# A change to a kernel

A Trainium2 kernel in Tile. Each change is traced through the code before it is run; then its result is given, and at the end why.

## The inputs

From the reference program:

~~~python
D_MODEL = 2048
BATCH = 1
SEQ = 512
DEPTH = 1
CHUNK = 64
MIX_WIDTH = D_MODEL
ATT_WIDTH = MIX_WIDTH // 2
HG_WIDTH = MIX_WIDTH - ATT_WIDTH
ATT_HEAD_DIM = 128
ATT_HEADS = ATT_WIDTH // ATT_HEAD_DIM
ATT_LEFT_CHUNKS = 8
ATT_BAND = ATT_LEFT_CHUNKS + 1
MAX_REL = 128
HG_EXPAND = 128
HG_HEADS = HG_WIDTH // HG_EXPAND
HG_KDIM = HG_EXPAND
HG_FDIM = HG_HEADS * HG_KDIM
HG_VDIM = HG_WIDTH // HG_HEADS
IN_SPLITS = (ATT_WIDTH, ATT_WIDTH, ATT_WIDTH, ATT_WIDTH, HG_FDIM, HG_FDIM, HG_WIDTH, HG_WIDTH)
IN_COLS = sum(IN_SPLITS)
EPS = 1e-6
MEM_LEN = 256
A_HEADS = 6
A_HEAD_DIM = 128
A_KV_RANK = 256
IDX_HEADS = 16
IDX_DIM = 64
TOPK_MAX = 256
Q_BLOCK = 128
B_HEADS = 12
B_KV_HEADS = 2
B_HEAD_DIM = 64
WINDOW = 128
BAND_BLOCK = 128
C_HEADS = 4
C_HEAD_DIM = 128
NUM_BUCKETS = 32
MAX_DISTANCE = 128
A_WIDTH = A_HEADS * A_HEAD_DIM
B_WIDTH = B_HEADS * B_HEAD_DIM
B_KV_WIDTH = B_KV_HEADS * B_HEAD_DIM
C_WIDTH = C_HEADS * C_HEAD_DIM
N_BRANCH = 3
IN_COLS_2 = sum(IN_SIZES)
def setup_inputs(seed=0):
    out = dict(first_inputs(seed))
    for name, value in second_inputs(seed + 1).items():
        if name != "x":
            out[name + "_2"] = value
    return out
def setup_inputs(seed=0):
    import zlib
    import numpy as np
    out = dict(_drawn_inputs(seed))
    spreads = {}
    factors = {'b_ada': 5.398,
     'q_norm_g': 8.0,
     'k_norm_g': 8.0,
     'rel_bias': 2.688,
     'lower_bounds': 2.795,
     'norm_g_2': 4.366,
     'kv_norm_g_2': 8.0,
     'idx_k_ln_g_2': 8.0,
     'idx_k_ln_b_2': 8.0,
     'q_norm_a_2': 8.0,
     'k_norm_a_2': 8.0,
     'q_norm_b_2': 8.0,
     'k_norm_b_2': 8.0,
     'sinks_b_2': 200.0,
     'mem_norm_g_2': 8.0,
     'q_norm_c_2': 8.0,
     'k_norm_c_2': 8.0,
     'gate_bias_2': 8.0}
    for name, (base, spread) in spreads.items():
        noise = np.random.default_rng([zlib.crc32(name.encode()), seed]).standard_normal(out[name].shape)
        drawn = base * np.exp(spread * noise) if base else spread * noise
        out[name] = __import__('jax').numpy.asarray(drawn.astype(out[name].dtype))
    for name, factor in factors.items():
        out[name] = (out[name] * factor).astype(out[name].dtype)
    return out
~~~

## The kernel

This version passes the check below. Parts that the changes do not touch are left out, as marked.

~~~python
from contextlib import ExitStack
import numpy as np
import concourse.bass as bass
import concourse.tile as tile
from concourse import mybir
from concourse._compat import with_exitstack
F32 = mybir.dt.float32
F32R = mybir.dt.float32r
U8 = mybir.dt.uint8
AF = mybir.ActivationFunctionType
ALU = mybir.AluOpType
PSUM = bass.MemoryType.PSUM
DRAM = bass.MemoryType.DRAM
P = 128
T = 512
KT = 16
NQ = T // P
MEM = 256
EPS = 1e-6
BIG = 1e30
HUGE = 3.0e38
TOPK = 128
LEVELS = (64, 32, 16, 8, 4, 2, 1)
V = {}
_n = 0
for _name, _w in (
    ("c", 16), ("norm_g", 16), ("b_scale", 16), ("b_shift", 16), ("b_gate", 16), ("q_norm_g", 1),
    ("k_norm_g", 1), ("hg_norm_g", 1), ("lb0", 8), ("lb1", 8), ("norm_g_2", 16), ("mem_norm_g", 16),
    ("q_norm_a", 1), ("k_norm_a", 1), ("q_norm_b", 1), ("k_norm_b", 1), ("q_norm_c", 1), ("k_norm_c", 1),
    ("kv_norm_g", 2), ("ln_g", 1), ("ln_b", 1), ("sinks", 12), ("gate_bias", 48),
):
    V[_name] = (_n, _w)
    _n += _w
NV = _n
HEADS = [(kind, h) for h in range(8) for kind in ("h", "a")]
N_SEQ = 6
OPS = ("B11", "T3", "T2", "T4", "T1", "B21", "B22")
def head_cols(kind, h):
    if kind == "a":
        return [0 + h * P, 1024 + h * P, 2048 + h * P, 3072 + h * P]
    return [5120 + h * P, 4096 + h * P, 6144 + h * P, 7168 + h * P]
PP = 4
LN19 = 43.749117
SW, SL, LW, SB, LB = 4, 4, 4, 4, 4
MORE, KK, GL = 2, 2, 5
ADD1, ADD2, ADD3 = ("dddd",) * 4, "dddd", "dddd"
def plan():
    heads = [("m", h) for h in range(4)] + [("k",)] + [("w", j) for j in range(6)] + [("d", h) for h in range(6)]
    out, n = [], 0
    for i, h in enumerate(heads):
        out.append(h)
        while n < GA + (24 - GA - GZ) * i // (len(heads) - 1) and i < len(heads) - 1:
            out.append(("g", n))
            n += 1
    return out + [("g", i) for i in range(n, 24)]
GA, GZ = 1, 3
PLAN = plan()
PAT, PAT2, XN, NP = [2, 2, 2, 2, 1, 2, 0, 2, 3, 4, 2, 2, 3, 5, 2, 4], 2, 2, 2
PM, EV, EK, ES, ET, EC = "g", "g", "v", "g", "g", "g"
RAW = 6
O_SLOTS = ("B11", "T1", "T2", "B21")
CO1, TMP1 = 9, 4
CO, TMP = 9, 4
@with_exitstack
def two_blocks_kernel(ctx: ExitStack, tc: tile.TileContext, a: dict, out: bass.AP, tap=None):
    nc = tc.nc
    tap = tap or (lambda *_: None)
    cp = ctx.enter_context(tc.tile_pool(name="const", bufs=1))
    hp = ctx.enter_context(tc.tile_pool(name="ops", bufs=1))
    wp = ctx.enter_context(tc.tile_pool(name="w", bufs=2))
    pg = ctx.enter_context(tc.tile_pool(name="pg", bufs=1, space=PSUM))
    ps = ctx.enter_context(tc.tile_pool(name="ps", bufs=2, space=PSUM))
    dp = ctx.enter_context(tc.tile_pool(name="dram", bufs=1, space=DRAM))
    nc.scalar.preload_act_table_set("natural_log_exp_and_others")
    vec = cp.tile([P, NV], F32, name="vec")
    nc.sync.dma_start(vec, a["vec"])
    con = cp.tile([P, 384], F32, name="con")
    nc.sync.dma_start(con, a["con"])
    ident, blk, tri = con[:, 0:128], con[:, 128:256], con[:, 256:384]
    ones = cp.tile([P, P], F32, name="ones")
    nc.vector.memset(ones, 1.0)
    one = ones[:, 0:1]
    eps = cp.tile([P, 1], F32, name="eps")
    nc.vector.memset(eps, EPS)
    def vc(name, i=0):
        o, w = V[name]
        return vec[:, o + i:o + i + 1]
    def vs(name):
        o, w = V[name]
        return vec[:, o:o + w]
    wk = [None]
    def wtile(name, shape=(P, T), tag=None, bufs=None, dtype=F32):
        return wk[0].tile(list(shape), dtype, name=name, tag=tag or name, bufs=bufs)
    n_co, n_tmp = [CO1], [TMP1]
    def small(name):
        return wtile(name, (P, NQ), bufs=3)
    def co():
        return wtile("co", bufs=n_co[0])
    def tmp(shape=(P, T)):
        return wtile("tmp", shape, bufs=n_tmp[0])
    def on(names, i):
        return nc.gpsimd if names[i % len(names)] == "g" else nc.vector
    def split(hi, lo, src, eng=None):
        nc.scalar.copy(hi, src)
        (eng or nc.vector).tensor_tensor(lo, src, hi.bitcast(F32), ALU.subtract)
    def load(src, n=1024):
        raw = wp.tile([P, n], F32, name="raw", tag="raw", bufs=RAW)
        nc.sync.dma_start(raw, src)
        return raw
    def wsplit(raw, nb, eng=None):
        parts = []
        for i in range(0, nb, LW):
            w = min(LW, nb - i) * P
            r = raw[:, i * P:i * P + w]
            hi = wp.tile([P, w], F32R, name="whi", tag="whi", bufs=SB)
            lo = wp.tile([P, w], F32R, name="wlo", tag="wlo", bufs=LB)
            for j in range(0, w, SW * P):
                c = slice(j, min(j + SW * P, w))
                nc.scalar.copy(hi[:, c], r[:, c])
            for j in range(0, w, SL * P):
                c = slice(j, min(j + SL * P, w))
                (eng or nc.vector).tensor_tensor(lo[:, c], r[:, c], hi.bitcast(F32)[:, c], ALU.subtract)
            parts += [(hi[:, k:k + P], lo[:, k:k + P]) for k in range(0, w, P)]
        return parts
    def load_split(src, nb, eng=None):
        return wsplit(load(src, nb * P), nb, eng)
    def mm3(o, wh, wl, xh, xl, start, stop, **kw):
        nc.tensor.matmul(o, wh, xh, start=start, stop=False, **kw)
        nc.tensor.matmul(o, wh, xl, start=False, stop=False, **kw)
        nc.tensor.matmul(o, wl, xh, start=False, stop=stop, **kw)
    def mm8(o, w, x, start, stop, **kw):
        n = len(w)
        for k in range(n):
            nc.tensor.matmul(o, w[k][0], x[k][0], start=start and k == 0, stop=False, **kw)
            nc.tensor.matmul(o, w[k][0], x[k][1], start=False, stop=False, **kw)
        for k in range(n):
            nc.tensor.matmul(o, w[k][1], x[k][0], start=False, stop=stop and k == n - 1, **kw)
    banks = ["g0", "g1", "g2"]
    def gtile(*shape):
        banks.append(banks.pop(0))
        return pg.tile([P, *shape], F32, name="g", tag=banks[-1])
    def gemm(src, X, n=T):
        o = gtile(n)
        for u in range(2):
            mm8(o, load_split(src[u], 8), X[8 * u:8 * u + 8], u == 0, u == 1)
        return o
    def new_ops(names=OPS, slots=None):
        return {n: tuple(hp.tile([P, 8, 256], F32R, name=f"{n}{p}", tag=f"{s}{p}") for p in "hl")
                for n, s in zip(names, slots or names)}
    def prod(w, op, o=None):
        first = o is None
        if first:
            o = gtile(256)
        mm8(o, w, [tuple(x[:, k] for x in op) for k in range(8)], first, True, skip_group_check=not first)
        return o
    def pair(src, ops, adds="pppp"):
        r11, r21, r22, r12 = load(src[0, 0]), load(src[1, 0]), load(src[1, 1]), load(src[0, 1])
        c1, c2 = co(), co()
        c1a, c1b, c2a, c2b = c1[:, :256], c1[:, 256:], c2[:, :256], c2[:, 256:]
        eng = [nc.gpsimd if e == "p" else nc.vector for e in adds]
        s1 = wp.tile([P, 1024], F32, name="raw", tag="raw", bufs=RAW)
        eng[0].tensor_tensor(s1, r21, r22, ALU.add)
        g = prod(wsplit(r11, 8), ops["B11"])
        nc.scalar.copy(c1a, g)
        eng[1].tensor_tensor(r21, r11, r21, ALU.subtract)
        g5 = prod(wsplit(s1, 8), ops["T1"])
        nc.scalar.copy(c2b, g5)
        eng[2].tensor_tensor(r11, s1, r11, ALU.subtract)
        prod(wsplit(r11, 8), ops["T2"], g)
        nc.scalar.copy(c1b, g)
# ... lines 171 to 173 left out
        nc.vector.tensor_tensor(c2b, g, c2b, ALU.add)
        eng[3].tensor_tensor(r12, r12, r11, ALU.subtract)
        prod(wsplit(r12, 8), ops["B22"], g5)
        nc.vector.tensor_tensor(c1b, g5, c1b, ALU.add)
# ... lines 178 to 181 left out
    def single(src, ops):
        c = co()
        g3 = gtile(256)
        for u, (n0, n1) in enumerate((("B11", "T1"), ("B21", "B22"))):
            w = load_split(src[u], 8)
            g = prod(w, ops[n0])
            for k in range(8):
                mm3(g3, *w[k], ops[n1][0][:, k], ops[n1][1][:, k], u == k == 0, u == 1 and k == 7)
            if u == 0:
                nc.scalar.copy(c[:, :256], g)
# ... lines 192 to 194 left out
    def newton_rstd(pm, n, y, t):
        nc.scalar.activation(t, pm, AF.Ln, bias=eps, scale=1.0 / n)
        nc.scalar.activation(y, t, AF.Exp, scale=-0.5)
        nc.scalar.activation(t, y, AF.Square)
        nc.vector.scalar_tensor_tensor(t, pm, n * EPS, t, ALU.add, ALU.mult)
        nc.vector.scalar_tensor_tensor(y, t, 3.0 * n, y, ALU.subtract, ALU.mult)
    def gscaled(name, col, f):
        g = cp.tile([P, col.shape[1]], F32, name=name)
        nc.vector.tensor_scalar(g, col, f, None, ALU.mult)
        return g
    def head_norm(src, mat, n, g, o, w=T):
        sq = tmp()
        nc.scalar.activation(sq[:, :w], src, AF.Square)
        pm = ps.tile([P, T], F32, name="pm", tag="t")
        nc.tensor.matmul(pm[:, :w], mat, sq[:, :w], start=True, stop=True)
        y = wtile("rs", bufs=1)
        newton_rstd(pm[:, :w], n, y[:, :w], sq[:, :w])
        nc.vector.scalar_tensor_tensor(o, src, g, y[:, :w], ALU.mult, ALU.mult)
    def sigmoid(src, o, nbias=None):
        if nbias is None:
            nc.scalar.activation(o, src, AF.Exp, scale=-1.0)
        else:
            nc.scalar.activation(o, src, AF.Exp, scale=-1.0, bias=nbias)
        nc.vector.tensor_scalar(o, o, 1e19, None, ALU.min)
        nc.scalar.activation(o, o, AF.Ln, bias=one)
        nc.scalar.activation(o, o, AF.Exp, scale=-1.0)
    def silu(x):
        s = tmp()
        sigmoid(x, s)
        nc.vector.tensor_tensor(x, x, s, ALU.mult)
    def to_tokens(src, o, n=NQ):
        pt = ps.tile([P, n, P], F32, name="pt", tag="t")
        for i in range(n):
            nc.tensor.transpose(pt[:, i], src[:, i * P:(i + 1) * P], ident)
        nc.scalar.copy(o, pt)
    def softmax_pv(*args, **kw):
        vtok, po, rows = args[2:5]
        pv(softmax(*args[:2], *args[5:], **kw), vtok, po, rows, args[5])
    def softmax(qT, kT, spans, strip=None, masks=None, nsink=None, sink=None):
# ... lines 234 to 243 left out
        for grp in groups:
            sb = ps.tile([P, T], F32, name="s", tag="s")
            pp = wtile("pp", bufs=PP)
            for i, o in grp:
                s = sb[:, o:o + ws[i]]
                pi[i] = pp[:, o:o + ws[i]]
                one = slice(i, i + 1)
                nc.tensor.matmul(s, qT[:, i * P:(i + 1) * P], kT[:, spans[i][0]:spans[i][1]], start=True, stop=True)
                if strip is None:
                    nc.vector.tensor_reduce(nm[:, one], s, mybir.AxisListType.X, ALU.max, negate=True)
                    nc.scalar.activation(pi[i], s, AF.Exp, bias=nm[:, one], accum_out=sm[:, one])
                    continue
# ... lines 256 to 267 left out
        for i in order:
            nc.vector.tensor_scalar(pi[i], pi[i], sm[:, i:i + 1], None, ALU.mult)
        return [(i, pi[i], ws[i]) for i in order]
    def pv(probs, vtok, po, rows, spans):
        for i, p, w in probs:
            nb = w // P
            pt = ps.tile([P, nb, P], F32, name="pt", tag="t")
            for j in range(nb):
                nc.tensor.transpose(pt[:, j], p[:, j * P:(j + 1) * P], ident)
            pT = tmp((P, nb, P))
            nc.scalar.copy(pT, pt)
            for j in range(nb):
                nc.tensor.matmul(po[rows, i * P:(i + 1) * P], vtok(spans[i][0] // P + j), pT[:, j],
                                 start=j == 0, stop=j == nb - 1)
    full = [(0, (i + 1) * P) for i in range(NQ)]
    band = [(max(i - 1, 0) * P, (i + 1) * P) for i in range(NQ)]
    allmem = [(0, MEM)] * NQ
    every = slice(0, P)
    g_q1 = gscaled("g_q1", vs("q_norm_g"), -0.5 / P * P ** -0.5)
    g_k1 = gscaled("g_k1", vs("k_norm_g"), -0.5 / P)
    g_hg = gscaled("g_hg", vs("hg_norm_g"), -0.5 / P)
    g_mem = gscaled("g_mem", vs("mem_norm_g"), -0.5 / 2048)
    g_x = gscaled("g_x", vs("norm_g"), -0.5 / 2048)
    g_x2 = gscaled("g_x2", vs("norm_g_2"), -0.5 / 2048)
    g_qa = gscaled("g_qa", vs("q_norm_a"), -0.5 / P * P ** -0.5)
    g_ka = gscaled("g_ka", vs("k_norm_a"), -0.5 / P)
    g_qb = gscaled("g_qb", vs("q_norm_b"), -0.5 / 64 * 64 ** -0.5)
    g_kb = gscaled("g_kb", vs("k_norm_b"), -0.5 / 64)
    g_qc = gscaled("g_qc", vs("q_norm_c"), -0.5 / P * P ** -0.5)
    g_kc = gscaled("g_kc", vs("k_norm_c"), -0.5 / P)
    g_kv = gscaled("g_kv", vs("kv_norm_g"), -0.5 / 256)
    g_ln = gscaled("g_ln", vs("ln_g"), -0.5 / 64)
    nsink = gscaled("nsink", vs("sinks"), -1.0)
    ngate = gscaled("ngate", vs("gate_bias"), -1.0)
    lb = cp.tile([P, 8], F32, name="lb")
    lb1 = cp.tile([P, 8], F32, name="lb1")
    lbt = cp.tile([P, 8], F32, name="lbt")
    nc.vector.tensor_tensor(lbt, vs("lb0"), vs("lb1"), ALU.max)
    nc.vector.tensor_tensor(lb, vs("lb0"), lbt, ALU.subtract)
    nc.vector.tensor_tensor(lb1, vs("lb1"), lbt, ALU.subtract)
    nc.scalar.activation(lb, lb, AF.Exp)
    nc.scalar.activation(lb1, lb1, AF.Exp)
    nc.vector.tensor_tensor(lbt, lb, lb1, ALU.add)
    nc.vector.reciprocal(lbt, lbt)
    nc.vector.tensor_tensor(lb, lb, lbt, ALU.mult)
    nc.vector.tensor_scalar(lb1, lb, -1.0, 1.0, ALU.mult, ALU.add)
    llb1 = cp.tile([P, 8], F32, name="llb1")
    nc.vector.tensor_scalar(llb1, lb1, 1e-37, None, ALU.max)
    nc.scalar.activation(llb1, llb1, AF.Ln)
    cs = cp.tile([P, 16], F32, name="cs")
    sigmoid(vs("c"), cs)
    nc.vector.tensor_tensor(cs, cs, vs("c"), ALU.mult)
    mod_a = cp.tile([P, KT], F32, name="mod_a")
    mod_s = cp.tile([P, KT], F32, name="mod_s")
    gate = cp.tile([P, KT], F32, name="gate")
    def mod_group(i, done, bank=False):
        acc = ps.tile([P, T], F32, name="macc_p", tag="t") if bank else wtile("macc", bufs=1)
        for u in range(8):
            w = load(a["w_ada"][i, u])
            for j in range(2):
                kin = 2 * u + j
                w_, c = w[:, j * T:(j + 1) * T], cs[:, kin:kin + 1]
                if kin == 0:
                    nc.vector.tensor_scalar(acc, w_, c, None, ALU.mult)
                else:
                    nc.vector.scalar_tensor_tensor(acc, w_, c, acc, ALU.mult, ALU.add)
            if u < 7:
                yield
        if bank:
            t = wtile("macc", bufs=1)
            nc.scalar.copy(t, acc)
            acc = t
        pm = ps.tile([P, 4], F32, name="pm4", tag="t")
        for j in range(4):
            nc.tensor.matmul(pm[:, j:j + 1], acc[:, j * P:(j + 1) * P], ones[:, 0:1], start=True, stop=True)
        done(pm)
        yield
    def gates():
        for i in range(4):
            c = slice(4 * i, 4 * i + 4)
            yield from mod_group(8 + i, lambda pm: nc.vector.tensor_tensor(gate[:, c], pm, vs("b_gate")[:, c], ALU.add))
    kc_d = dp.tile([4, P, MEM], F32, name="kc_d")
    vc_d = dp.tile([P, 2, 512], F32, name="vc_d")
    ka_d = dp.tile([6, P, T], F32, name="ka_d")
    va_d = dp.tile([6, P, T], F32, name="va_d")
    y_d = dp.tile([8, P, 2 * T], F32, name="y_d")
    x1_d = dp.tile([KT, P, T], F32, name="x1_d")
    o_d = dp.tile([8, P, 2 * T], F32, name="o_d")
    g_d = dp.tile([48, P, T], F32, name="g_d")
    n_w = [0]
    with tc.tile_pool(name="start", bufs=1) as wk[0]:
        mr = [hp.tile([P, 8, MEM], F32, name="mr", tag=f"T4{p}") for p in "hl"]
        for i in range(2):
            nc.sync.dma_start(mr[i], a["mem"][i])
        X = [wtile("x", tag=f"x{kt}") for kt in range(KT)]
        xrs = wtile("rs")
        bank = []
        def mem_path():
            pm = ps.tile([P, T], F32, name="pm", tag="t")
            for i in range(8):
                sq = wtile("sq", bufs=2)
                nc.scalar.activation(sq, mr[i // 4][:, i % 4 * 2:i % 4 * 2 + 2].rearrange("p a b -> p (a b)"), AF.Square)
                for j in range(2):
                    kt = 2 * i + j
                    nc.tensor.matmul(pm[:, :MEM], ones, sq[:, j * MEM:(j + 1) * MEM], start=kt == 0, stop=kt == 15)
            mrs = wtile("mrs", (P, MEM))
            sq = wtile("sq", bufs=2)
            newton_rstd(pm[:, :MEM], 2048, mrs, sq[:, :MEM])
            mt = [tuple(hp.tile([P, 8, MEM], F32R, name="mn", tag=f"{n}{p}") for p in "hl") for n in ("T3", "T2")]
            M = []
            for kt in range(KT):
# ... lines 379 to 381 left out
                m = tuple(x[:, kt % 8] for x in mt[kt // 8])
                split(m[0], m[1], t[:, :MEM])
                M.append(m)
            for h in range(4):
                g = gtile(MEM)
                for u in range(2):
                    for k, w in enumerate(load_split(a["w_mem_k"][h, u], 8, on(EK, u))):
                        kt = u * 8 + k
                        mm3(g, *w, *M[kt], kt == 0, kt == 15)
                    if u == 0:
                        yield
                kc, sq = wtile("kc", (P, MEM), tag="mrs"), wtile("sq", bufs=2)
                nc.scalar.activation(sq[:, :MEM], g, AF.Square)
                pm = ps.tile([P, T], F32, name="pm", tag="t")
                nc.tensor.matmul(pm[:, :MEM], ones, sq[:, :MEM], start=True, stop=True)
                newton_rstd(pm[:, :MEM], P, kc, sq[:, :MEM])
                nc.vector.scalar_tensor_tensor(kc, g, g_kc, kc, ALU.mult, ALU.mult)
# ... lines 399 to 401 left out
            for u in range(8):
                raw = load(a["w_mem_v"][u])
                for k in range(2):
                    kt = 2 * u + k
                    wh, wl = (wp.tile([P, T], F32R, name=n, tag=n, bufs=k) for n, k in (("whi", SB), ("wlo", LB)))
                    split(wh, wl, raw[:, k * T:(k + 1) * T], on(EV, k))
                    for j in range(2):
                        mh, ml = (m[:, j * P:(j + 1) * P] for m in M[kt])
                        mm3(gv[j], mh, ml, wh, wl, kt == 0, kt == 15)
                if u < 7:
                    yield
# ... lines 413 to 417 left out
        def x_norm():
            pm = ps.tile([P, T], F32, name="pm", tag="o", bufs=1)
            for kt in range(KT):
                nc.sync.dma_start(X[kt], a["xT"][kt])
                sq = wtile("t3", bufs=2)
                nc.scalar.activation(sq, X[kt], AF.Square)
                nc.tensor.matmul(pm, ones, sq, start=kt == 0, stop=kt == 15)
                if kt % 2:
                    yield
            newton_rstd(pm, 2048, xrs, wtile("t3", bufs=2))
        def put(n, j, src):
            split(ops[n][0][:, j], ops[n][1][:, j], src)
        def prep(kt):
            c = slice(kt, kt + 1)
            x = X[kt]
            ready.append(kt)
            on(PM, kt % 2).tensor_tensor(x, x, xrs, ALU.mult)
            nc.scalar.activation(x, x, AF.Identity, bias=mod_s[:, c], scale=mod_a[:, c])
            if kt < 8:
                put("B11", kt, x[:, :256])
                t = wtile("sq", bufs=2)[:, :256]
                on(ET, 0).tensor_tensor(t, x[:, 256:], x[:, :256], ALU.subtract)
                put("T1", kt, t)
        def mods(n0, n1):
            for i in range(n0, n1):
                def done(pm):
                    c = slice(2 * i, 2 * i + 2)
                    nc.vector.scalar_tensor_tensor(mod_a[:, c], pm[:, 0:2], 1.0, vs("b_scale")[:, c], ALU.add, ALU.add)
                    nc.vector.tensor_tensor(mod_a[:, c], mod_a[:, c], g_x[:, c], ALU.mult)
                    nc.vector.tensor_tensor(mod_s[:, c], pm[:, 2:4], vs("b_shift")[:, c], ALU.add)
                    todo.extend((2 * i, 2 * i + 1))
                yield from mod_group(i, done, True)
        def columns(kt):
            assert kt in ready
            x, j = X[kt], kt % 8
            if kt < 8:
                t = wtile("t3", (P, 2, 256), dtype=F32R, bufs=2)
                split(t[:, 0], t[:, 1], x[:, 256:])
                act = (tuple(x[:, j] for x in ops["B11"]), (t[:, 0], t[:, 1]))
            else:
                put("B21", j, x[:, :256])
                put("B22", j, x[:, 256:])
                t = wtile("t2", (P, 3, 256), tag="t3", bufs=2)
                on(EC, 0).tensor_tensor(t[:, 0], x[:, 256:], X[j][:, 256:], ALU.subtract)
                on(EC, 1).tensor_tensor(t[:, 1], t[:, 0], X[j][:, :256], ALU.add)
                on(EC, 2).tensor_tensor(t[:, 2], x[:, :256], t[:, 1], ALU.subtract)
                put("T3", j, t[:, 0])
                put("T2", j, t[:, 1])
                put("T4", j, t[:, 2])
                act = tuple(tuple(x[:, j] for x in ops[n]) for n in ("B21", "B22"))
            for n, w in enumerate(load_split(a["w_seq"][kt], N_SEQ, on(ES, kt // 4))):
                for h in range(2):
                    mm3(bank[n][:, h], *w, *act[h], kt == h == 0, kt == 15 and h == 1)
        ops = new_ops(("B11", "T1", "B21", "B22"))
        todo, ready = [], []
        mem, mod, xn = mem_path(), mods(0, 8), x_norm()
        def preps(n):
            for _ in range(n):
                if todo:
                    prep(todo.pop(0))
# ... lines 478 to 487 left out
        bank += [ps.tile([P, 2, 256], F32, name="s", tag="s") for _ in range(2)]
        bank += [ps.tile([P, 2, 256], F32, name="po", tag="o", bufs=1)]
# ... lines 490 to 494 left out
    with tc.tile_pool(name="heads", bufs=1) as wk[0]:
# ... lines 496 to 498 left out
        AT = wtile("AT")
        nc.gpsimd.memset(AT, 0.0)
        c_seq = []
        for n in range(N_SEQ):
            t = co()
            nc.scalar.copy(t, bank[n].rearrange("p a b -> p (a b)"))
            c_seq.append(t)
        def next_pair():
            if c_seq:
                return c_seq.pop(0), c_seq.pop(0)
            n_w[0] += 1
            return pair(a["w_in"][n_w[0] - 1], ops, ADD1[n_w[0] % 4])
        def half_of(d, i):
            return d[i // 2, :, i % 2 * T:i % 2 * T + T]
        def emit_y(o, z, dst):
            nc.vector.tensor_tensor(z, o, z, ALU.mult)
            nc.sync.dma_start(dst, z)
        def att_head(h, dst):
            strip = wtile("strip")
            nc.sync.dma_start(strip, a["strip1"][h])
            q, k = next_pair()
            head_norm(q, ones, P, g_q1, q)
            head_norm(k, ones, P, g_k1, k)
            probs = softmax(q, k, full, strip)
            yield
            v, z = next_pair()
            vt = wtile("vt", (P, NQ, P))
            to_tokens(v, vt)
            silu(z)
            po = ps.tile([P, T], F32, name="po", tag="o", bufs=1)
            pv(probs, lambda j: vt[:, j], po, every, full)
            emit_y(po, z, dst)
            tap(f"att{h}", z)
            yield
        def half2(t, m):
            return t.rearrange("p (n m) -> p n m", m=m)
        def hg_head(h, dst):
            c = slice(h, h + 1)
            b = wtile("b")
            k, q = next_pair()
            e, s = tmp(), wtile("rs", bufs=1)
            nc.scalar.activation(e, k, AF.Exp, scale=-1.0)
            nc.vector.tensor_scalar(e, e, 1e19, None, ALU.min)
            nc.scalar.activation(s, e, AF.Ln, bias=one)
            nc.vector.scalar_tensor_tensor(k, k, -LN19, s, ALU.max, ALU.add)
            nc.scalar.activation(s, s, AF.Exp, scale=-1.0)
            nc.scalar.activation(s, s, AF.Ln, scale=lb1[:, c], bias=lb[:, c])
            for i in range(NQ):
                t = slice(i * P, (i + 1) * P)
                nc.vector.tensor_tensor_scan(b[:, t], ones, s[:, t], 0.0, ALU.mult, ALU.add)
            kb = wtile("kb")
            nc.vector.scalar_tensor_tensor(kb, k, llb1[:, c], b, ALU.subtract, ALU.add)
            nc.scalar.activation(k, k, AF.Exp, scale=-1.0, bias=llb1[:, c])
            silu(q)
            for lv, m in enumerate(LEVELS):
                n = T // (2 * m)
                half = lambda t: t.rearrange("p (n two m) -> p n two m", two=2, m=m)
                bv, kv, qv = half(b), half(kb), half(q)
                ref = bv[:, :, 0, m - 1:m].to_broadcast([P, n, m])
                D = tmp()
                E = half(D)
                nc.gpsimd.tensor_tensor(E[:, :, 0], ref, kv[:, :, 0], ALU.subtract)
                nc.vector.tensor_tensor(E[:, :, 1], bv[:, :, 1], ref, ALU.subtract)
                nc.scalar.activation(D, D, AF.Exp)
                nc.vector.tensor_tensor(E[:, :, 1], E[:, :, 1], qv[:, :, 1], ALU.mult)
                pl = ps.tile([P, 256], F32, name="pl", tag="s")
                for i in range(NQ):
                    x = D[:, i * P:(i + 1) * P]
                    nc.tensor.matmul(pl[:, i * 64:(i + 1) * 64], x, half(x)[:, :, 1], start=True, stop=True)
                blocks = lambda t: t.rearrange("p (a n) m -> p a n m", a=NQ)
                mask = half2(lmask[:, lv * 64:(lv + 1) * 64], m)[:, None].to_broadcast([P, NQ, 64 // m, m])
                nc.vector.copy_predicated(blocks(half(AT)[:, :, 1]), mask, blocks(half2(pl, m)))
            pl = ps.tile([P, T], F32, name="pl", tag="s")
            for i in range(NQ):
                t = slice(i * P, (i + 1) * P)
                nc.tensor.matmul(pl[:, t], k[:, t], q[:, t], start=True, stop=True)
            nc.vector.copy_predicated(AT.rearrange("p (a n) -> p a n", a=NQ),
                                      lmask[:, 7 * 64:][:, None].to_broadcast([P, NQ, P]),
                                      pl.rearrange("p (a n) -> p a n", a=NQ))
            yield
            v, z = next_pair()
            vt = wtile("vt", (P, NQ, P))
            to_tokens(v, vt)
            b3 = b.rearrange("p (n m) -> p n m", m=P)
            kd = tmp((P, 3, P))
            nc.gpsimd.tensor_tensor(kd, b3[:, :3, P - 1:P].to_broadcast([P, 3, P]),
                                    kb.rearrange("p (n m) -> p n m", m=P)[:, :3], ALU.subtract)
            nc.scalar.activation(kd, kd, AF.Exp)
            kt_ = tmp((P, 3, P))
            to_tokens(kd.rearrange("p n m -> p (n m)"), kt_, 3)
            nc.scalar.activation(b, b, AF.Exp)
            nc.vector.tensor_tensor(q[:, P:], q[:, P:], b[:, P:], ALU.mult)
            pu = ps.tile([P, 3, P], F32, name="pu", tag="s")
            for i in range(3):
                nc.tensor.matmul(pu[:, i], kt_[:, i], vt[:, i], start=True, stop=True)
            S = tmp((P, 3, P))
            nc.vector.tensor_copy(S[:, 0], pu[:, 0])
            for i in (1, 2):
                nc.vector.scalar_tensor_tensor(S[:, i], S[:, i - 1], b[:, i * P + P - 1:i * P + P], pu[:, i],
                                               ALU.mult, ALU.add)
            po = ps.tile([P, T], F32, name="po", tag="o", bufs=1)
            for i in range(NQ):
                t = slice(i * P, (i + 1) * P)
                nc.tensor.matmul(po[:, t], vt[:, i], AT[:, t], start=True, stop=i == 0)
                if i:
                    nc.tensor.matmul(po[:, t], S[:, i - 1], q[:, t], start=False, stop=True)
            silu(z)
            head_norm(po, ones, P, g_hg, v)
            emit_y(v, z, dst)
            tap(f"hg{h}", z)
            yield
        gates_rest = mod = gates()
        for h in range(8):
            two = hg_head(h, half_of(y_d, 2 * h)), att_head(h, half_of(y_d, 2 * h + 1))
            for part in range(4):
                next(two[part % 2])
                if h >= 6:
                    next(mod)
    R2 = ctx.enter_context(tc.tile_pool(name="r2", bufs=1)).tile([P, T], F32, name="R2")
    with tc.tile_pool(name="out1", bufs=1) as wk[0]:
        slots = ("T4", "T1", "B21", "B22")
        Y = []
        def rows_of_y(n0, n1):
            for i in range(n0, n1):
                if i % 2 == 0:
                    yh[0] = [hp.tile([P, 4, T], F32R, name="y", tag=f"{slots[i // 2]}{p}") for p in "hl"]
                t = load(y_d[i])
                for k in range(2):
                    part = tuple(x[:, i % 2 * 2 + k] for x in yh[0])
                    split(*part, t[:, k * T:(k + 1) * T])
                    Y.append(part)
        yh = [None]
        rows_of_y(0, 7)
# ... lines 632 to 635 left out
        for i, k1 in ((0, 14), (1, 12)):
# ... lines 637 to 644 left out
            for kt in range(k1):
                mm3(g, *w[kt], *Y[kt], kt == 0, False)
            started.append((g, w, raw, k1))
        rows_of_y(7, 8)
        def y_gemm(i):
            if i > 1:
                return gemm(a["w_out"][i], Y)
            g, w, raw, k1 = started[i]
            if raw is not None:
                w += wsplit(raw[:, 4 * P:], 4)
            for kt in range(k1, KT):
                mm3(g, *w[kt], *Y[kt], False, kt == 15)
            return g
        ops = new_ops(OPS[:3])
        X = [None] * KT
        sacc = wtile("sacc")
        for i in range(KT):
# ... lines 662 to 673 left out
            if i == 0:
                nc.gpsimd.tensor_copy(sacc, sq)
            else:
                nc.gpsimd.tensor_tensor(sacc, sacc, sq, ALU.add)
            nc.scalar.activation(x, x, AF.Copy, scale=g_x2[:, n:n + 1])
            if n < 8:
                split(ops["B11"][0][:, n], ops["B11"][1][:, n], x[:, :256])
                nc.vector.tensor_tensor(x[:, 256:], x[:, 256:], x[:, :256], ALU.subtract)
            else:
                j = n - 8
                t = wtile("t3", (P, 2, 256))
                nc.vector.tensor_tensor(t[:, 0], x[:, 256:], X[j][:, 256:], ALU.subtract)
                nc.gpsimd.tensor_tensor(t[:, 1], t[:, 0], X[j][:, :256], ALU.subtract)
                split(ops["T2"][0][:, j], ops["T2"][1][:, j], t[:, 0])
                split(ops["T3"][0][:, j], ops["T3"][1][:, j], t[:, 1])
                nc.gpsimd.tensor_tensor(X[j][:, :256], x[:, :256], t[:, 0], ALU.subtract)
        pm = ps.tile([P, T], F32, name="pm", tag="t")
        nc.tensor.matmul(pm, ones, sacc, start=True, stop=True)
        newton_rstd(pm, 2048, R2, sacc)
        ops.update(new_ops(OPS[3:]))
        for n, f in (("T4", lambda j: X[j][:, :256]), ("T1", lambda j: X[j][:, 256:]),
                     ("B21", lambda j: X[j + 8][:, :256]), ("B22", lambda j: X[j + 8][:, 256:])):
            for j in range(8):
                split(ops[n][0][:, j], ops[n][1][:, j], f(j))
    n_w[0], n_co[0], n_tmp[0] = 0, CO, TMP
    with tc.tile_pool(name="branches", bufs=1) as wk[0]:
        def pair2():
            n_w[0] += 1
            c = pair(a["w_in_2"][n_w[0] - 1], ops, ADD2)
            for t in c:
                nc.vector.tensor_tensor(t, t, R2, ALU.mult)
            return c
        ikw = single(a["w_ikw"], ops)
        nc.vector.tensor_tensor(ikw, ikw, R2, ALU.mult)
        piw = ps.tile([P, NQ, P], F32, name="pt", tag="t")
        for i in range(NQ):
            nc.tensor.transpose(piw[:, i], ikw[:, i * P:(i + 1) * P], ident)
        iw = wtile("iw", (P, NQ, 16))
        nc.vector.tensor_scalar(iw, piw[:, :, 0:16], 16 ** -0.5 * 64 ** -0.5, None, ALU.mult)
        pm = ps.tile([P, T], F32, name="pm", tag="t")
        nc.tensor.matmul(pm, blk, ikw, start=True, stop=True)
        ik = wtile("kk", bufs=KK)
        top = slice(64, P)
        nc.vector.scalar_tensor_tensor(ikw[top], pm[top], -1.0 / 64, ikw[top], ALU.mult, ALU.add)
        head_norm(ikw, blk, 64, g_ln, ik)
        nc.vector.tensor_scalar(ik[top], ik[top], vc("ln_b")[top], None, ALU.add)
        nc.sync.dma_start(ik[0:64], ik[top])
        ckv = pair2()
        pm = ps.tile([P, T], F32, name="pm", tag="t")
        for i in range(2):
            sq = tmp()
            nc.scalar.activation(sq, ckv[i], AF.Square)
            nc.tensor.matmul(pm, ones, sq, start=i == 0, stop=i == 1)
        y = wtile("rs", bufs=1)
        newton_rstd(pm, 256, y, tmp())
        C = []
        for i in range(2):
            nc.vector.scalar_tensor_tensor(ckv[i], ckv[i], g_kv[:, i:i + 1], y, ALU.mult, ALU.mult)
            ch, cl = (wtile("pp", bufs=PP, dtype=F32R) for _ in range(2))
            split(ch, cl, ckv[i])
            C.append((ch, cl))
        def kv_up(u0, u1):
            for u in range(u0, u1):
                w = load_split(a["w_kv"][u], 4)
                for j in range(2):
                    g = gtile(T)
                    for kt in range(2):
                        mm3(g, *w[2 * j + kt], *C[kt], kt == 0, kt == 1)
                    if u < 3:
                        k = wtile("kk", bufs=KK)
                        head_norm(g, ones, P, g_ka, k)
                        nc.sync.dma_start(ka_d[2 * u + j], k)
                    else:
                        v, vt = tmp(), wtile("vt", (P, NQ, P))
                        nc.scalar.copy(v, g)
                        to_tokens(v, vt)
                        nc.sync.dma_start(va_d[2 * u - 6 + j], vt.rearrange("p a b -> p (a b)"))
        sels = [None] + [wtile(f"sel{i}", (P, (i + 1) * P)) for i in range(1, NQ)]
        for h2 in range(8):
            if h2 % 2 == 0:
                iqs = pair2()
            if h2 < 6:
                kv_up(h2, h2 + 1)
            iq = iqs[h2 % 2]
            for h in (2 * h2, 2 * h2 + 1):
                r = slice(64 * (h % 2), 64 * (h % 2) + 64)
                for i in range(1, NQ):
                    w = (i + 1) * P
                    sc = sels[i]
                    s = ps.tile([P, T], F32, name="s", tag="s")
                    nc.tensor.matmul(s[:, :w], iq[r, i * P:(i + 1) * P], ik[r, :w], start=True, stop=True)
                    p = tmp()
                    nc.scalar.activation(p[:, :w], s[:, :w], AF.Relu)
                    if h == 0:
                        nc.vector.tensor_scalar(sc, p[:, :w], iw[:, i, 0:1], None, ALU.mult)
                    else:
                        nc.vector.scalar_tensor_tensor(sc, p[:, :w], iw[:, i, h:h + 1], sc, ALU.mult, ALU.add)
        def choose():
            for i in range(1, NQ):
                sc = sels[i]
                nc.vector.tensor_tensor(sc[:, i * P:], sc[:, i * P:], tri, ALU.min)
                tap(f"score{i}", sc)
                m8 = wtile("m8", (P, 8), bufs=2)
                for r in range(TOPK // 8):
                    tc.keep_in_program_order(nc.vector.max(m8, sc))
                    nc.vector.match_replace(sc, m8, sc, -HUGE)
                    yield
                nc.vector.tensor_scalar(sc, sc, -2.9e38, -BIG, ALU.is_gt, ALU.mult)
        rounds = choose()
        def more(n):
            for _ in range(n):
                next(rounds, None)
        def mem_head(h):
            kv = wtile("strip")
            nc.sync.dma_start(kv[:, :MEM], kc_d[h])
            nc.sync.dma_start(kv[:, MEM:].rearrange("p (a b) -> p a b", a=2), vc_d[:, :, h * P:(h + 1) * P])
            q, z = pair2()
            head_norm(q, ones, P, g_qc, q)
            silu(z)
            po = ps.tile([P, T], F32, name="po", tag="o", bufs=1)
            softmax_pv(q, kv[:, :MEM], lambda j: kv[:, MEM + j * P:MEM + (j + 1) * P], po, every, allmem)
            emit_y(po, z, half_of(o_d, h))
        kvb = []
        def window_kv():
            v_, z = pair2()
            k, vt = wtile("kk", bufs=KK), wtile("vt", (P, NQ, P))
            head_norm(v_, blk, 64, g_kb, k)
            to_tokens(z, vt)
            kvb.extend((k, vt))
        def window_heads(j):
            k, vt = kvb
            q, z = pair2()
            head_norm(q, blk, 64, g_qb, q)
            silu(z)
            po = ps.tile([P, T], F32, name="po", tag="o", bufs=1)
            strip = wtile("strip", (P, 2, 256))
            nc.sync.dma_start(strip, a["strip_b"][j])
            for g in range(2):
                r = slice(64 * g, 64 * g + 64)
                hd = j + 6 * g
                softmax_pv(q[r], k[r], lambda i: vt[:, i, r], po, r, band, strip[:, g],
                           nsink=nsink[:, hd:hd + 1], sink=vc("sinks", hd))
            emit_y(po, z, half_of(o_d, 4 + j))
        def chosen_head(h):
            more(99)
            k, vt, strip = wtile("kk", bufs=KK), wtile("vt", (P, NQ, P)), wtile("strip")
            nc.sync.dma_start(k, ka_d[h])
            nc.sync.dma_start(vt.rearrange("p a b -> p (a b)"), va_d[h])
            nc.sync.dma_start(strip, a["strip_a"][h])
            q, z = pair2()
            head_norm(q, ones, P, g_qa, q)
            silu(z)
            po = ps.tile([P, T], F32, name="po", tag="o", bufs=1)
            softmax_pv(q, k, lambda j: vt[:, j], po, every, full, strip, masks=sels)
            emit_y(po, z, half_of(o_d, 10 + h))
        def branch_gates(i):
            for j, t in enumerate(pair2()):
                n = 2 * i + j
                sigmoid(t, t, ngate[:, n:n + 1])
                nc.sync.dma_start(g_d[n], t)
# ... lines 834 to 837 left out
    with tc.tile_pool(name="tail", bufs=1) as wk[0]:
        O = []
        def rows_of_o(i):
            if i % 2 == 0:
                yh[0] = [hp.tile([P, 4, T], F32R, name="y", tag=f"{O_SLOTS[i // 2]}{p}") for p in "hl"]
            t = load(o_d[i])
            for k in range(2):
                part = tuple(x[:, i % 2 * 2 + k] for x in yh[0])
                split(*part, t[:, k * T:(k + 1) * T])
                O.append(part)
        ops = new_ops(OPS[4:], ("T3", "B22", "T4"))
        G = [None] * KT
        put = lambda n, j, src: split(ops[n][0][:, j], ops[n][1][:, j], src)
        for i in range(KT):
            n = i // 2 + 8 * (i % 2)
# ... lines 853 to 867 left out
            for bi, (k0, k1) in enumerate(((0, 4), (4, 10), (10, 16))):
                if bi == 1:
                    o = ps.tile([P, T], F32, name="s", tag="s")
                else:
                    o = gtile(T)
                for kt in range(k0, k1):
                    mm3(o, *wu[kt], *O[kt], kt == k0, kt == k1 - 1)
                d = m if bi == 0 else gs[bi]
                nc.vector.tensor_tensor(d, o, gs[bi], ALU.mult)
                if bi:
                    nc.gpsimd.tensor_tensor(m, m, d, ALU.add)
            if n < 8:
                t = wtile("t1", (P, 256))
                nc.gpsimd.tensor_tensor(t, m[:, 256:], m[:, :256], ALU.subtract)
                put("T1", n, t)
            else:
                j, f = n - 8, G[n - 8]
                put("B21", j, m[:, :256])
                put("B22", j, m[:, 256:])
                nc.gpsimd.tensor_tensor(f[:, 256:], m[:, 256:], f[:, 256:], ALU.subtract)
                nc.gpsimd.tensor_tensor(m[:, 256:], f[:, 256:], f[:, :256], ALU.add)
                nc.gpsimd.tensor_tensor(m[:, :256], m[:, :256], m[:, 256:], ALU.subtract)
        ops.update(new_ops(OPS[:4], O_SLOTS))
        for n, f in (("B11", lambda j: G[j][:, :256]), ("T3", lambda j: G[j][:, 256:]),
# ... lines 892 to 902 left out
def _chunks(w):
    k, n = w.shape
    w = w.reshape(k // 1024, 8, P, n // P, P).transpose(3, 0, 2, 1, 4)
    return np.ascontiguousarray(w).reshape(n // P, k // 1024, P, 1024)
def _units(w, n_k, per):
    n = w.shape[1] // P
    w = w.reshape(n_k, P, n // per, per, P).transpose(2, 1, 3, 0, 4)
    return np.ascontiguousarray(w).reshape(n // per, P, per * n_k * P)
def _cols(v):
    return v.reshape(-1, P).T
def _bucket(n):
    n = np.maximum(n, 0)
    nf = np.maximum(n, 1).astype(np.float32)
    large = 16 + (np.log(nf / np.float32(16)) / np.float32(np.log(8.0)) * np.float32(16)).astype(np.int32)
    return np.where(n < 16, n, np.minimum(large, 31))
def _arrays(i):
# ... lines 919 to 924 left out
    parts = {
# ... lines 926 to 928 left out
        "hg_norm_g": _cols(i["hg_norm_g"][0]), "lb0": _cols(i["lower_bounds"][0]),
        "lb1": _cols(i["lower_bounds"][1]), "norm_g_2": _cols(i["norm_g_2"][0]),
        "mem_norm_g": _cols(i["mem_norm_g_2"][0]), "q_norm_a": _cols(i["q_norm_a_2"][0]),
        "k_norm_a": _cols(i["k_norm_a_2"][0]), "q_norm_b": _cols(rep(i["q_norm_b_2"][0])),
# ... lines 933 to 974 left out
    at = {
        "m": lambda h: [cut(4688 + h * P, P), cut(5200 + h * P, P)], "k": lambda: [cut(3664, 256)],
        "w": lambda j: [bq[j], bg[j]], "d": lambda h: [cut(h * P, P), cut(2128 + h * P, P)],
        "g": lambda i: [cut(5712 + i * 256, 256)],
    }
# ... lines 980 to 1000 left out
def kernel(**inputs):
# ... lines 1002 to 1005 left out
    aps = {
        k[3:-5]: nc.dram_tensor(k, v.shape, mybir.dt.from_np(v.dtype), kind="ExternalInput").ap()
        for k, v in arrays.items()
    }
    out = nc.dram_tensor("out_0_dram", (2048, T), F32, kind="ExternalOutput").ap()
    with tile.TileContext(nc, schedule_with_timeline_sim=True) as tc:
        two_blocks_kernel(tc, aps, out)
    r = run_bass_kernel_spmd(nc, [arrays], core_ids=[0])
    return np.ascontiguousarray(r.results[0]["out_0_dram"].T)[None]
~~~

## The check

Each version is built for the chip and then run in the instruction-level simulator with its race detector on. The run must end, and the outputs must be finite and agree with the reference within bounds. A version can fail by a data race, a semaphore race, a deadlock, NaN or inf, wrong values, a read of memory that it has not written, or a refusal by the build. The simulator fills memory that was never written with NaN and refuses most reads of bytes that still belong to an earlier tile. Tile gives a tile its slot at its first write; tiles of one tag take their slots in the order in which the code first writes them, while other ready work may be reordered; a deadlock over slots is found when the kernel is built.

## Change 1, to the kernel above

~~~diff
--- before.py
+++ after.py
@@ -39,7 +39,7 @@
     if kind == "a":
         return [0 + h * P, 1024 + h * P, 2048 + h * P, 3072 + h * P]
     return [5120 + h * P, 4096 + h * P, 6144 + h * P, 7168 + h * P]
-PP = 4
+PP = 3
 LN19 = 43.749117
 SW, SL, LW, SB, LB = 4, 4, 4, 4, 4
 MORE, KK, GL = 2, 2, 5
@@ -59,7 +59,7 @@
 PM, EV, EK, ES, ET, EC = "g", "g", "v", "g", "g", "g"
 RAW = 6
 O_SLOTS = ("B11", "T1", "T2", "B21")
-CO1, TMP1 = 9, 4
+CO1, TMP1 = 10, 4
 CO, TMP = 9, 4
 @with_exitstack
 def two_blocks_kernel(ctx: ExitStack, tc: tile.TileContext, a: dict, out: bass.AP, tap=None):
~~~

### Trace

1. Hunk 1 sets `PP` from 4 to 3. It is the slot count of tag "pp", used by `pp = wtile("pp", bufs=PP)` in `softmax` (pools "heads" and "branches") and by `ch, cl = (wtile("pp", bufs=PP, dtype=F32R) for _ in range(2))` in "branches". Hunk 2 sets `CO1` from 9 to 10, the slot count of tag "co" while `n_co[0]` is `CO1`, which is during "heads". `CO` stays 9, and no PSUM tag or semaphore is named in either hunk.

2. Space in "heads": a "co" tile is [128, 512] fp32, 2048 bytes per partition. One more adds 2048 bytes. A "pp" tile is also [128, 512] fp32, so one fewer removes 2048 bytes. The net change is 0 bytes. In "branches", "co" keeps 9 slots and "pp" drops one, so that pool shrinks by 2048 bytes. Neither pool outgrows the passing kernel.

3. Does the tenth "co" slot harm anything in "heads"? The first six go to `c_seq` by `t = co()` for n = 0..5. Later pairs take two each through `c1, c2 = co(), co()`. A tenth slot only lets a later `pair` write sooner into bytes that no live tile owns. It removes no required release, so hunk 2 creates no cycle.

4. Are three "pp" slots enough for `att_head`? Its `full` spans have widths 128, 256, 384 and 512, 1280 columns in total. At 512 columns per tile that needs at least three tiles. They are likely all live together: `softmax` returns them all in `probs`, which `pv` reads. The construction of `groups` is in lines left out of `softmax`. A grouping of 128+384, 256 and 512 would fit exactly; that grouping cannot be confirmed here. This place stays open and the finding must not rest on it.

5. `window_heads` uses `band`, widths 128, 256, 256, 256: 896 columns, at least two tiles. `mem_head` uses `allmem`, four of 256: two tiles at least. Each `softmax_pv` consumes its probabilities in the same call, so these demands can fit in three slots. `chosen_head` has the demand of step 4.

6. Now the `C` list in "branches". For i = 0 the generator creates two "pp" tiles, and `split(ch, cl, ckv[i])` writes them: `nc.scalar.copy(hi, src)` first writes ch0, then the `tensor_tensor` subtract first writes cl0. Slots 0 and 1 are taken. For i = 1, ch1 takes slot 2 at its copy. Then cl1 is first written by the subtract, and it is the fourth tile of a tag with three slots. It must wait until one of ch0, cl0 or ch1 is released.

7. When are those released? `C.append((ch, cl))` keeps them, and `kv_up` reads them by `mm3(g, *w[2 * j + kt], *C[kt], kt == 0, kt == 1)`. The calls are `if h2 < 6: kv_up(h2, h2 + 1)`, so u runs 0 to 5.
   - First trip, u = 0, j = 0: kt = 0 reads ch0 and cl0, then kt = 1 reads ch1 and cl1 into the same `g`.
   - Middle trip, u = 3, j = 0: the same four tiles are read for the v half, again both kt.
   - Last trip, u = 5, j = 1: kt = 0 is the last read of ch0 and cl0, and kt = 1 is the last read of ch1 and cl1.

8. Could ch0 or cl0 be released before cl1 is written? Their last reads are in the twelfth group (u = 5, j = 1). The eleven groups before it each contain a kt = 1 matmul reading cl1. Those groups rotate over three PSUM tags, "g0", "g1", "g2" with bufs=1, so the fourth group's `g` cannot take its bank until an earlier one is finished and evacuated by `head_norm` or `nc.scalar.copy(v, g)`. An earlier one finishes only after its cl1 matmul. Reordering therefore cannot bring the last read of ch0 ahead of the write of cl1.

9. Could ch1 free its slot instead? Its last read is in the last group, which likewise needs the banks of earlier groups, and those wait on cl1. The cycle is: cl1's subtract waits for a slot, the slot waits for the u = 5 matmuls, and these wait for groups reading cl1. With four slots it closed exactly, since 2 × 2 = 4 tiles.

10. Does some other line supply a slot? "branches" is a new pool with its own "pp" tag, and no softmax runs in it before `C` is built. All three slots are filled by `C` itself. No printed line copies or drops ch0 early.

11. Ranking: the `C` cycle is certain on every schedule and is met at slot allocation while building. The attention demand of step 4, if it needed a fourth tile, would be the same kind of failure, earlier. No space refusal precedes it by step 2. The forecast is a slot deadlock found when the kernel is built.

Verdict before the run: it deadlocks (chance of passing: 3 in 100).

### Result

The version deadlocked.

~~~text
DeadlockException: Deadlock detected!
Tile strip_15623 (needed by I-15624, InstDMACopy from kernel.py::788) is waiting for a slot of tag 'strip' (without tag= or offset=, a tile's tag is its name) of pool 'branches' (bufs=1); all of that tag's slots are held by strip_15027.
Tile pp_13519 (needed by I-13521, InstTensorTensor from kernel.py::105) is waiting for a slot of tag 'pp' (without tag= or offset=, a tile's tag is its name) of pool 'branches' (bufs=3); all of that tag's slots are held by pp_13513, pp_13514, pp_13518.
Tile raw_14255 (needed by I-14256, InstDMACopy from kernel.py::108) is waiting for a slot of tag 'raw' (without tag= or offset=, a tile's tag is its name) of pool 'w' (bufs=6); all of that tag's slots are held by raw_13928, raw_13930, raw_13932, raw_13934, raw_13938, raw_14179.
Tile whi_13975 (needed by I-13977, InstTensorCopy from kernel.py::119) is waiting for a slot of tag 'whi' (without tag= or offset=, a tile's tag is its name) of pool 'w' (bufs=4); all of that tag's slots are held by whi_13778, whi_13854, whi_13940, whi_13944.
Tile s_13832 (needed by I-13833, InstMatmult from kernel.py::764) is waiting for a slot of tag 's' (without tag= or offset=, a tile's tag is its name) of pool 'ps' (bufs=2); all of that tag's slots are held by s_13822, s_13827.
Tile g_13878 (needed by I-13879, InstMatmult from kernel.py::128) is waiting for a slot of tag 'g1' of pool 'pg' (bufs=1); all of that tag's slots are held by g_13782.
Tile g_13948 (needed by I-13949, InstMatmult from kernel.py::134) is waiting for a slot of tag 'g0' of pool 'pg' (bufs=1); all of that tag's slots are held by g_13802.
If the tiles on a line above must be live at the same time, raise bufs= for their tag or give some of them another tag.
  line 1011, in kernel: with tile.TileContext(nc, schedule_with_timeline_sim=True) as tc:
~~~

## Trying a fix

Steps 6 to 9 found this: `pp_13519`, wanted by the `InstTensorTensor` I-13521, is cl1; `pp_13513`, `pp_13514` and `pp_13518` are ch0, cl0 and ch1, in `bufs=3` of "branches". That pool needs four slots; "heads", absent from the message, can keep three.

~~~diff
--- before.py
+++ after.py
@@ -92,5 +92,5 @@
     def wtile(name, shape=(P, T), tag=None, bufs=None, dtype=F32):
         return wk[0].tile(list(shape), dtype, name=name, tag=tag or name, bufs=bufs)
-    n_co, n_tmp = [CO1], [TMP1]
+    n_co, n_tmp, n_pp = [CO1], [TMP1], [PP]
     def small(name):
         return wtile(name, (P, NQ), bufs=3)
@@ -244,5 +244,5 @@
         for grp in groups:
             sb = ps.tile([P, T], F32, name="s", tag="s")
-            pp = wtile("pp", bufs=PP)
+            pp = wtile("pp", bufs=n_pp[0])
             for i, o in grp:
                 s = sb[:, o:o + ws[i]]
@@ -696,5 +696,5 @@
             for j in range(8):
                 split(ops[n][0][:, j], ops[n][1][:, j], f(j))
-    n_w[0], n_co[0], n_tmp[0] = 0, CO, TMP
+    n_w[0], n_co[0], n_tmp[0], n_pp[0] = 0, CO, TMP, PP + 1
     with tc.tile_pool(name="branches", bufs=1) as wk[0]:
         def pair2():
@@ -730,5 +730,5 @@
         for i in range(2):
             nc.vector.scalar_tensor_tensor(ckv[i], ckv[i], g_kv[:, i:i + 1], y, ALU.mult, ALU.mult)
-            ch, cl = (wtile("pp", bufs=PP, dtype=F32R) for _ in range(2))
+            ch, cl = (wtile("pp", bufs=n_pp[0], dtype=F32R) for _ in range(2))
             split(ch, cl, ckv[i])
             C.append((ch, cl))
~~~

`n_pp` gives "heads" three slots and "branches" four, so cl1 gets its slot and `kv_up` can run. "heads" still trades 2048 bytes of "pp" for 2048 of "co"; "branches" returns to the passing kernel's sizes. Both printed users of the tag name one count within each pool. The remaining risks are a left-out use of `PP` and the unseen `groups`, though no "heads" tile was stuck in the message. A pass is likely. Chance of passing: 93 in 100.

The patched version passed the check.

The pass confirms that three "pp" slots suffice in "heads", beside ten "co" slots, and four in "branches"; the patched version was not run on a chip. The patch cures the fault and adds no ordering. It gives up the 2048 bytes per partition that the change saved in "branches". Whether `chosen_head` could run with three slots there remains untested. The fear of a left-out use of `PP` was a guess, and the run met no failure from one.

## Why change 1 failed

The rule comes from the message and the check's text: a tile takes its slot at its first write and waits while all `bufs` slots of its tag are held in that pool. A list whose tiles are all read in every group therefore needs all its slots at once where, as here, the last group cannot start before an earlier one has finished. Before the change, `PP = 4` covered the 2 × 2 tiles of `C` exactly. The other tags in the message are likely the queue behind that wait.

On a chip. The build stops while the instructions are being ordered, so no program exists and nothing reaches a chip.

The trace in hindsight. The forecast was right, and steps 6 to 9 decided it. The order of release in step 8 holds: groups one to four have no `pair2` between them, so the fourth takes the first one's bank. Step 9's "With four slots it closed exactly" holds of the slot count only: with four slots cl1 does not wait and there is no cycle. Step 4 rested on left-out lines of `softmax` and stayed open. The patched version passed with three "pp" slots in "heads", which settles it for `att_head`; `chosen_head`, which ran with four, is not settled. Step 3's view that the tenth "co" slot is harmless fits the pass, since the patched version keeps that slot.

To carry over. When a shared `bufs` constant is lowered, count the tiles of that tag at every use, including lists such as `C` that borrow it and stay live across later loops, and check whether any holder can be released before the last one is written.
